# A change to a kernel

A Trainium2 kernel in raw Bass. Each change is traced through the code before it is run; then its result is given, and at the end why.

## The inputs

From the reference program:

~~~python
D_MODEL = 1024
BATCH = 1
SEQ = 256
DEPTH = 2
GRID_W = 64
CTX_LEN = 256
EPS = 1e-6
GLA_HEADS = 4
GLA_DV = D_MODEL // 2 // GLA_HEADS
GLA_DK = GLA_DV // 2
GLA_RANK = 16
GLA_NORMALIZER = 16.0
GLA_CHUNK = 64
CONV_CH = D_MODEL // 2
CONV_WIDTH = 31
ATT_HEAD_DIM = 128
ATT_HEADS = D_MODEL // ATT_HEAD_DIM
ATT_KV_HEADS = max(1, ATT_HEADS // 4)
ATT_BLOCK = 128
ROPE_THETA = 10000.0
MOE_GROUPS = 4
MOE_EXPERTS_PER_GROUP = 4
MOE_EXPERTS = MOE_GROUPS * MOE_EXPERTS_PER_GROUP
MOE_TOP_K = 2
MOE_HIDDEN = D_MODEL // 2
N_EVEN = (DEPTH + 1) // 2
N_ODD = DEPTH // 2
EVEN_SPLITS = [GLA_HEADS * GLA_DK, GLA_HEADS * GLA_DK, GLA_HEADS * GLA_DV, GLA_HEADS * GLA_DV,
               GLA_RANK, GLA_RANK, CONV_CH, CONV_CH]
EVEN_IN = int(sum(EVEN_SPLITS))
EVEN_MIX = GLA_HEADS * GLA_DV + CONV_CH
ODD_IN = (ATT_HEADS + 2 * ATT_KV_HEADS) * ATT_HEAD_DIM
ODD_MIX = ATT_HEADS * ATT_HEAD_DIM
kernel_name = "hybrid_gla_conv_gqa_hmoe_dit"
~~~

The reference program's inputs, by name, type and shape:

~~~text
x: float32 [1, 256, 1024]
c: float32 [1, 1024]
ctx: float32 [1, 256, 1024]
c_ctx: float32 [1024]
ada_w: float32 [2, 1024, 6144]
ada_b: float32 [2, 6144]
even_w_in: float32 [1, 1024, 2592]
even_dec_w_f: float32 [1, 16, 256]
even_dec_b_f: float32 [1, 256]
even_dec_w_b: float32 [1, 16, 256]
even_dec_b_b: float32 [1, 256]
even_gla_norm_g: float32 [1, 128]
even_conv_w: float32 [1, 31, 1, 512]
even_conv_b: float32 [1, 512]
even_conv_norm_g: float32 [1, 512]
even_conv_norm_b: float32 [1, 512]
even_w_out: float32 [1, 1024, 1024]
odd_w_in: float32 [1, 1024, 1536]
odd_q_norm_g: float32 [1, 128]
odd_k_norm_g: float32 [1, 128]
odd_w_out: float32 [1, 1024, 1024]
moe_w_group: float32 [2, 1024, 4]
moe_b_group: float32 [2, 4]
moe_w_router: float32 [2, 1024, 4, 4]
moe_b_router: float32 [2, 4, 4]
moe_w_gate: float32 [2, 16, 1024, 512]
moe_w_up: float32 [2, 16, 1024, 512]
moe_w_down: float32 [2, 16, 512, 1024]
final_norm_g: float32 [1024]
~~~

## The kernel

This version passes the check below. Parts that the changes do not touch are left out, as marked.

~~~python
from contextlib import ExitStack
import numpy as np
import concourse.bass as bass
from concourse import mybir
ALU = mybir.AluOpType
ACT = mybir.ActivationFunctionType
F32 = mybir.dt.float32
I32 = mybir.dt.int32
U32 = mybir.dt.uint32
AX_X = mybir.AxisListType.X
P = 128
D = 1024
KC = D // P
# ... lines 14 to 24 left out
NEXP, EPG = 16, 4
HID = 512
HC = HID // P
# ... lines 28 to 33 left out
NE = (NEXP + 1, NEXP)
# ... lines 35 to 50 left out
def constant_table():
# ... lines 52 to 63 left out
    for g, (_, a, n, scales) in enumerate(ADA_GROUPS):
# ... lines 65 to 84 left out
def moe_blocks(l):
    out = [("g", l, 0), ("u", l, 0)]
    for e in range(1, NE[l]):
        out += [("g", l, e), ("u", l, e), ("d", l, e - 1)] if e < NEXP else [("g", l, e), ("d", l, e - 1), ("u", l, e)]
    return out + [("d", l, NE[l] - 1)]
# ... lines 90 to 103 left out
def ring_places(freed, loaded, front):
    at = {b: k for k, b in enumerate(freed)}
    freed, loaded = ([b for b in blocks if b not in BESIDE] for blocks in (freed, loaded))
    slot, need = {}, {}
    for k, b in enumerate(loaded):
        slot[b] = k if k < SLOTS else slot[freed[k - SLOTS]]
        need[b] = 0 if k < SLOTS else at[freed[k - SLOTS]] + 1
# ... lines 111 to 116 left out
    for n, b in enumerate(BESIDE):
        slot[b], nth[b], need[b] = SLOTS + n, sum(c[1] <= b[1] for c in BESIDE), 0
    after = range(len(freed), len(freed) + 3)
    order = sorted(at, key=at.get)
    return [slot[b] for b in order] + [k % SLOTS for k in after], [nth[b] for b in order], [need[b] for b in order]
def hybrid_dit(nc, A, out):
    stream, loads, front = weight_stream()
    SLOT, NTH, NEED = ring_places(stream, loads, front)
    at = {b: i for i, b in enumerate(stream)}
    ctx = ExitStack()
    with ctx:
# ... lines 128 to 130 left out
        def sem(name):
            if name not in sems:
                sems[name] = ctx.enter_context(nc.semaphore(name))
            return sems[name]
        ring = sb("ring", [P, SLOTS, BW])
        xh = sb("xh", [P, 8 * D])
        gm = sb("gm", [P, 6 * D])
# ... lines 138 to 145 left out
        ps = ctx.enter_context(nc.psum_tensor("ps", [P, 8, 512], F32))
        h2_rows = nc.dram_tensor("h2_rows", (NT * P, D), F32, kind="Internal").ap()
        y_rows = nc.dram_tensor("y_rows", ((NEXP + MAXOV) * CAP[0], D), F32, kind="Internal").ap()
        x = xh[:, 0:4 * D].rearrange("p (j n) -> p j n", j=NT)
        hT = xh[:, 4 * D:8 * D].rearrange("p (c n) -> p c n", c=KC)
        hT_tail = xh[:, 6 * D:8 * D].rearrange("p (c n) -> p c n", c=KC)
        gb = gm[:, 0:4 * D].rearrange("p (k n) -> p k n", k=4)
        mla = gm[:, 4 * D:6 * D]
        beside = (xh[:, 4 * D:8 * D], xh[:, 2 * D:6 * D], gm[:, 2 * D:6 * D])
# ... lines 155 to 168 left out
        xn = view(A_R, 2, D)
        xn0 = view(A_Q, NT, D)
# ... lines 171 to 181 left out
        hflat, gflat = xh[:, 4 * D:8 * D], gm[:, 0:4 * D]
# ... lines 183 to 188 left out
        h2s, xg, xgT = view(M_H2, 2, D), view(M_XG, 2, D), view(M_XT, 2, KC, P)
        hid, hidT, yb = view(M_HID, 2, HID), view(M_HT, 2, HC, P), view(M_Y, 2, D)
        yg = [hflat[:, 0:2048].rearrange("p (k n) -> p k n", k=2), modrow, view(M_XT, 2, D), view(M_HID, 2, D)]
        last_mix = view(M_H2, 512)
        q_tok, kv_tok = view(O_Q, 2, D), view(O_KV, NT, 512)
# ... lines 194 to 223 left out
        pick = hidT[:, 0, 2, :].rearrange("p (j n) -> p j n", j=NLAT)
        count_row, place = hidT[:, 0, 3, 0:CAP[0]], hidT[:, 1, 3, 0:2 * NT]
        first_hot = view(M_HID, 2, NT * CAP[0])
        key_hit = yb[:, :, 512:1024]
# ... lines 228 to 235 left out
        def arrival(i):
            return sem(f"block_in{min(SLOT[i], SLOTS)}")
        def arrived(eng, i):
            eng.wait_ge(arrival(i), 16 * NTH[i])
        def flat(i):
            return ring[:, SLOT[i], :] if SLOT[i] < SLOTS else beside[SLOT[i] - SLOTS]
        def blk(i):
            return flat(i).rearrange("p (c n) -> p c n", c=KC)
# ... lines 244 to 247 left out
        EB = (0, NE[0])
        XGB = ((0, 0), (NE[0] - NE[0] // 2, NE[0] // 2))
        LAST = NEXP
# ... lines 251 to 260 left out
        def wait_proj(eng, u):
# ... lines 262 to 264 left out
            elif n == 3:
                eng.wait_ge(sem("block_used"), at["ein", 0, kind] + 1)
# ... lines 267 to 270 left out
        def wait_oproj(eng, u):
            if oproj_last(u):
                eng.wait_ge(sem("block_used"), at["oin", 0, {"kv": 2, "q0": 0, "q1": 1}[OUNITS[u][0]]] + 1)
            else:
                eng.wait_ge(sem("oproj"), sum(1 for v in range(u + 1) if not oproj_last(v)))
        def wait_res(eng, l, u):
            n = NT if l == 0 else NLAT
            h, j = u // n, u % n
            if j == n - 1:
                eng.wait_ge(sem("block_used"), at["eout" if l == 0 else "oout", 0, h] + 1)
            else:
                eng.wait_ge(sem("res_ps"), (0 if l == 0 else 2 * (NT - 1)) + (n - 1) * h + j + 1)
        def wait_expert(eng, kind, l, e):
            if isinstance(e, int):
                if e < 0:
                    l, e = l - 1, e + NE[0]
                if l < 0:
                    return
                eng.wait_ge(sem("block_used"), at[kind, l, e] + 1)
            else:
                eng.wait_ge(sem("block_used"), 3 * e + (at[kind, l, 2] - 5))
        OV_XGT, OV_GU, OV_SILU, OV_HID, OV_HIDT, OV_D, OV_Y, OV_MIX = range(1, 9)
        OV_STEPS = (OV_Y, OV_MIX)
        OV_PLACE = (at["d", 0, LAST], at["d", 1, NEXP - 1] + 1)
        def xgt_copy(l, p, k):
            n = CAP[l]
            if l == 1:
# ... lines 298 to 304 stand in the diff
        def narrow(l, e):
            return l == 0 and isinstance(e, int) and e == LAST
        def hid_width(l):
            return 3 * P if l == 0 else HID // 2
        def y_copy(p, k):
            n = (512, 256)[k]
            return yb[:, p, 512 * k:512 * k + n], ps[:, 5 + k, 0:n]
        def store_y(tile, p, done):
            to = y_rows.rearrange("(t s) n -> t s n", s=CAP[0])[tile, :, :]
            nc.scalar.dma_start(to[:, 0:768], yb[0:CAP[0], p, 0:768]).then_inc(done, 16)
            nc.scalar.dma_start(to[:, 768:D].rearrange("(g q) n -> q g n", g=3),
                                yb[CAP[0]:P, p, 0:768].rearrange("q (g n) -> q g n", g=3)).then_inc(done, 16)
        def y_free(eng, e, p):
            if not (isinstance(e, int) and e < 2):
                eng.wait_ge(sem(f"y_stored{p}"), 16 * e - 16 * p)
        GATE_BANK = {(0, 2): (0, 2), (0, 5): (5, 7), (1, 2): (5, 6), (1, 5): (7, 1)}
        FIRST_IDX_BANK = (0, 4)
        H2_BANK = ((2, 4, 2, 6), (2, 2))
        def gate_unit(l, s, r, h):
            return (4 * (s // 3) + 2 * r + h) if l == 0 else 8 + 2 * (s // 3) + h
        def gate_slot(l, s, r):
            return (2 * (s // 3) + r) if l == 0 else s // 3
        MOD_AT = {(0, 0): (0, 4, 0), (0, 1): (KC * 4, 8, 2), (1, 0): (KC * 12, 12, 0), (1, 1): (KC * 12, 12, 6)}
        def mod(l, w, scale, c, r):
            o, n, first = MOD_AT[l, w]
            k = o + n * c + first + 2 * scale + r
# ... lines 331 to 334 left out
        def ada_last(g, h):
            l, a, n, _ = ADA_GROUPS[g]
            return at["ada", l, 2 * (a + n - 1) + h]
        def xn_of(k):
            return view(O_O, 2, D) if k == 2 else xn
# ... lines 340 to 350 left out
        def _(sp):
# ... lines 352 to 364 left out
            def expert_src(kind, l, e):
                if kind == "d":
                    return A["moe_w_down"][l, e, :, :].rearrange("(p c) n -> p (c n)", c=HC)
                return A["moe_w_gate" if kind == "g" else "moe_w_up"][l, e, :, :].rearrange(
                    "(p c) n -> p (c n)", c=KC)
            def load(i, s, wide=None):
                if NEED[i]:
                    sp.wait_ge(sem("block_used"), NEED[i])
                sp.dma_start(blk(i) if wide is None else wide, s).then_inc(arrival(i), 16)
            sp.dma_start(c_cols[:, 0, :], A["c"].rearrange("a (p c) -> p (a c)", c=KC)).then_inc(sem("c_in"), 16)
            sp.dma_start(c_cols[:, 1, :], A["c_ctx"].rearrange("(p c) -> p c", c=KC)).then_inc(sem("c_in"), 16)
            sp.dma_start(cst[:, :], A["consts"]).then_inc(sem("consts_in"), 16)
            def moe_stream(l):
                def expert_load(kind, e, to=None):
                    to = e if to is None else to
                    load(at[kind, l, to], expert_src(kind, l, e), wide=flat(at[kind, l, to]))
                for kind, e in [("g", 0), ("u", 0), ("g", 1), ("u", 1)]:
                    expert_load(kind, e)
                if l == 1:
                    sp.wait_ge(sem("block_used"), at["oin", 0, 1] + 1)
                    expert_load("g", 2)
                    sp.wait_ge(sem("q_rot"), 3)
                    expert_load("u", 2)
                expert_load("d", 0)
                if l == 0:
                    expert_load("g", 2)
                    sp.wait_ge(sem("h2_ps"), NT)
                    expert_load("u", 2)
                for kind, e in [("d", 1), ("g", 3), ("u", 3), ("d", 2), ("g", 4), ("u", 4)]:
                    expert_load(kind, e)
                if l == 1:
                    expert_load("d", 3)
                turn = [("d", 3), ("g", 5), ("u", 5), ("d", 4), ("g", 6), ("u", 6)]
                with sp.Fori(0, NEXP // 2 - 3) as t:
                    for kind, e in turn if l == 0 else turn[1:] + [("d", 5)]:
                        i = at[kind, l, e]
                        sp.wait_ge(sem("block_used"), NEED[i] + SLOTS * t)
                        sp.dma_start(flat(i), expert_src(kind, l, 2 * t + e)).then_inc(arrival(i), 16)
                if l == 0:
                    sp.wait_ge(sem("routed"), 1)
                    extra = sp.value_load(ov_e[:, 0:1], min_val=0, max_val=NEXP - 1)
                    for kind, e in [("d", NEXP - 3), ("g", NEXP - 1), ("u", NEXP - 1), ("d", NEXP - 2)]:
                        expert_load(kind, e)
                    expert_load("g", extra, LAST)
                    expert_load("d", NEXP - 1)
                    expert_load("u", extra, LAST)
# ... lines 411 to 418 stand in the diff
                sp.wait_ge(sem("routed"), l + 1)
                n = sp.value_load(ov_n, min_val=0, max_val=MAXOV)
                with sp.If(n > first):
                    with sp.Fori(first, n) as t:
                        e = sp.value_load(ov_e[:, bass.ds(t, 1)], min_val=0, max_val=NEXP - 1)
                        for k, kind in enumerate("gud"):
                            sp.wait_ge(sem("block_used"), i0 + k - SLOTS + 1)
                            sp.dma_start(flat(i0 + k), expert_src(kind, l, e))\
                              .then_inc(sem(f"ov_weights{l}"), 16)
                        sp.wait_ge(sem(f"ov_step{l}"), OV_STEPS[l] * (t - first) + OV_D)
                        sp.sem_inc(sem("waits_passed"), 1)
            for b in loads[:front]:
                load(at[b], src(b))
            for b in stream[front:at[("g", 0, 0)]]:
                load(at[b], src(b))
            moe_stream(0)
            for b in stream[at[("d", 0, LAST)] + 1:at[("g", 1, 0)]]:
                if b == ("oin", 0, 2):
                    for p in range(2):
                        sp.wait_ge(sem(f"y_stored{p}"), 256)
                if b == ("oout", 0, 0):
                    sp.wait_ge(sem(f"yg_in{NT - 1}"), 32)
                load(at[b], src(b))
            moe_stream(1)
            overflow_stream(1)
            sp.wait_ge(sem("out_stored"), 16 * NLAT)
        @block.tensor
        def _(pe):
            def mm(o, l, r, start=True, stop=True):
                return nc.tensor.matmul(o, l, r, start=start, stop=stop)
            def ada_block(g, n):
                l, a, _, _ = ADA_GROUPS[g]
                i = at["ada", l, 2 * a + n]
# ... lines 452 to 461 left out
                m.then_inc(sem("block_used"), 1)
            def ada_turn(g, bank):
                pe.wait_ge(sem("ada_added"), 2 * g + 2)
                w = 2 * ADA_GROUPS[g][2]
                for c in range(KC):
                    dims = modrow_of(g)[:, c * P:(c + 1) * P] if g == 0 else modrow_of(g)[:, c::KC]
                    m = mm(ps[:, bank, w * c:w * c + w], dims, cst[:, C_SEL:C_SEL + w])
                m.then_inc(sem("mod_cols"), 1)
            def gate_broadcast(l, s):
                col = C_SEL + 2 * (s - ADA_GROUPS[l + 1][1])
                for r in ((0, 1) if l == 0 else (0,)):
                    for h in range(2):
# ... lines 474 to 476 left out
                        mm(ps[:, GATE_BANK[l, s][h], :], cst[:, col + r:col + r + 1].to_broadcast([P, P]),
                           modrow_of(l + 1)[:, h * 512:(h + 1) * 512]).then_inc(sem("gate_rows"), 1)
            def first_norm():
# ... lines 480 to 483 left out
                def turned(c, bank):
                    for j in range(NT):
                        m = nc.tensor.transpose(ps[:, bank, j * P:(j + 1) * P], xn0[:, j, c * P:(c + 1) * P], ident)
# ... lines 487 to 533 left out
            def conv_sum(k, b):
# ... lines 535 to 538 left out
                for i in range(NPT):
                    m = mm(ps[:, b, :], ones, mix[:, 4 + i, :] if k == 0 else sq4[:, i, :], i == 0, i == NPT - 1)
                m.then_inc(sem("cn_sum"), 1)
            def conv_params():
                pe.wait_ge(sem("small_in"), 16 * N_SMALL)
                for i in range(NPT):
                    m = mm(ps[:, 4, 64 * i:64 * i + 35], par_rows[:, i * P:(i + 1) * P], cst[0:35, C_ID:C_ID + 35])
                m.then_inc(sem("par_ps"), 1)
            def gate_lines():
                pe.wait_ge(sem("z_ready"), 2)
                pe.wait_ge(sem("par_taken"), 1)
                for j in range(NT):
                    mm(ps[:, 4 + j, :], z_all[:, j * P:(j + 1) * P], dec_w).then_inc(sem("gate_lin"), 1)
            def cumulate():
                pe.wait_ge(sem("la_ready"), NT)
                for pt in range(2):
                    for d in range(2):
                        for j in range(NT):
                            m = mm(ps[:, 4 + 2 * pt + d, j * P:(j + 1) * P],
# ... lines 558 to 560 left out
            def project(kind, n):
# ... lines 562 to 568 left out
                if kind == "z":
                    pe.wait_ge(sem("small_in"), 16 * N_SMALL)
                    for c in range(KC):
                        m = mm(ps[0:32, b, :], w_z[:, c, :], hT[:, c, :], c == 0, c == KC - 1)
                    m.then_inc(sem("proj"), 1)
                    return None
                i = at[("ein", 0, kind)]
                if n == 0:
                    arrived(pe, i)
                for c in range(KC):
                    if u == 0:
                        pe.wait_ge(sem("hT0_dve" if c % 2 else "hT0_act"), c // 2 + 1)
                    if kind == "v":
                        m = mm(ps[:, b, :], hT[:, c, n * P:(n + 1) * P], blk(i)[:, c, :], c == 0, c == KC - 1)
                    else:
                        m = mm(ps[:, b, :], blk(i)[:, c, n * P:(n + 1) * P], hT[:, c, :], c == 0, c == KC - 1)
                m.then_inc(sem("block_used" if n == 3 else "proj"), 1)
# ... lines 586 to 621 left out
            def square_sums(heads):
                for h in heads:
                    pe.wait_ge(sem("o_taken"), h + 1)
                    mm(ps[:, O_BANK[h // 2][h % 2], :], ones, (qT if h % 2 == 0 else kT)[:, h // 2, :])\
                        .then_inc(sem("o_sumsq"), 1)
            def gla():
# ... lines 628 to 634 left out
                def scores(pt):
                    pe.wait_ge(sem("qk_ready"), 4 * pt + 4)
                    for d in range(2):
                        for j in range(NT):
                            for hh in range(2):
                                lo = 64 * hh
                                m = mm(ps[:, ATT_BANK[pt][2 * hh + d], j * P:(j + 1) * P],
# ... lines 642 to 644 left out
                def chunk_sums(pt, d):
                    for n in range(NCH):
                        lo = CHUNK * (n % 2)
                        for hh in range(2):
                            m = mm(ps[64 * hh:64 * hh + 64, KV_BANK[pt][d][n % 2], (n // 2) * P:(n // 2 + 1) * P],
# ... lines 650 to 704 left out
            def out_proj(l, blocks, operand, n_tiles, base):
                for h in range(2):
                    i = blocks[h]
                    arrived(pe, i)
                    for j in range(n_tiles):
# ... lines 710 to 712 left out
                        for c in range(KC):
                            m = mm(ps[:, u % 4, :], operand(c, j), blk(i)[:, c, :], c == 0, c == KC - 1)
                        m.then_inc(sem("block_used" if j == n_tiles - 1 else "res_ps"), 1)
                        if h == 1:
                            beside_out(l, j)
            def even_out():
                pe.wait_ge(sem("conv_ready"), NPT)
                pe.wait_ge(sem("gate_taken"), 4)
                i = at["eout", 0, 0]
                arrived(pe, i)
                for c in (4, 5, 6, 7, 0, 1, 2, 3):
# ... lines 724 to 727 left out
                    for j in range(NT):
                        m = nc.tensor.matmul(ps[:, j, :], mix[:, c, j * P:(j + 1) * P], blk(i)[:, c, :], start=(c == 4),
                                             stop=(c == 3), skip_group_check=True)
                        if c == 3:
                            m.then_inc(sem("block_used" if j == NT - 1 else "res_ps"), 1)
                    if c == 4:
                        square_sums((2, 3))
                i = at["eout", 0, 1]
                arrived(pe, i)
                for j in range(NT):
                    pe.wait_ge(sem("res_taken"), j + 1)
                    for c in range(KC):
                        m = mm(ps[:, j, :], mix[:, c, j * P:(j + 1) * P], blk(i)[:, c, :], c == 0, c == KC - 1)
                    m.then_inc(sem("block_used" if j == NT - 1 else "res_ps"), 1)
                    beside_out(0, j)
            def rows_and_router(l):
# ... lines 744 to 755 left out
                def expert_sums(tiles):
                    for j in tiles:
                        m = mm(ps[:, 1, 32 * j:32 * j + 20], logitsT[:, j * P:(j + 1) * P], cst[:, C_SUM:C_SUM + 20])
# ... lines 759 to 776 left out
                mm(ps[:, 1, 384:512], ones, cst[:, C_TRI:C_TRI + P])
# ... lines 778 to 792 left out
                else:
                    for e in range(2):
                        pe.wait_ge(sem("picked"), e + 1)
                        for j in range(NT):
                            m = mm(ps[0:CAP[0], FIRST_IDX_BANK[e], 0:1], first_hot[:, e, j * CAP[0]:(j + 1) * CAP[0]],
# ... lines 798 to 802 left out
                for k in range(2 * n):
                    m = mm(ps[:, IDX_BANK[l], 0:NTL], slot_hot[:, k, :], tile_hot[:, k * NTL:(k + 1) * NTL],
# ... lines 805 to 809 left out
            def do_product(l, p, up, w):
                bank = 1 if up else 0
                for c in range(KC):
                    if l == 0:
                        for g in range(3):
                            m = mm(ps[32 * g:32 * g + 32, bank, 0:3 * P], xgT[:, p, c, 32 * g:32 * g + 32],
                                   w[:, c, 0:3 * P], c == 0, c == KC - 1)
                        for g in range(3):
                            m = nc.tensor.matmul(ps[96:128, bank, g * P:(g + 1) * P], xgT[:, p, c, 32 * g:32 * g + 32],
# ... lines 819 to 822 left out
                    for g in range(2):
                        m = mm(ps[64 * g:64 * g + 64, bank, 0:256], xgT[:, p, c, 0:64],
                               wv[:, :, 2 * g:2 * g + 2], c == 0, c == KC - 1)
                return m
            def narrow_product(p, up, w):
                for c in range(KC):
                    for q in range(4):
                        m = mm(ps[32 * q:32 * q + 32, int(up), 0:P], xgT[:, p, c, 0:NARROW],
                               w[:, c, q * P:(q + 1) * P], c == 0, c == KC - 1)
                return m
            def narrow_down(p, w):
                for c in range(HC):
                    for q in range(4):
                        m = mm(ps[32 * q:32 * q + 32, 5, 0:256], hidT[:, p, c, 0:NARROW],
                               w[:, c, 256 * q:256 * q + 256], c == 0, c == HC - 1)
                return m
            def do_down(l, p, w):
                if l == 0:
                    def tokens(g, c):
                        return hidT[:, p, c, 32 * g:32 * g + 32]
                    for c in range(HC):
                        for g in range(3):
                            mm(ps[32 * g:32 * g + 32, 5, :], tokens(g, c), w[:, c, 0:512], c == 0, c == HC - 1)
                        for g in range(2):
                            nc.tensor.matmul(ps[96:128, 5, 256 * g:256 * g + 256], tokens(g, c), w[:, c, 768:D],
                                             start=c == 0 and g == 0, stop=c == HC - 1 and g == 1,
                                             skip_group_check=True)
                    for c in range(HC):
                        for g in range(3):
# ... lines 852 to 862 stand in the diff
                    for j in range(NLAT):
                        m = mm(ps[:, 2, CAP[1] * c:CAP[1] * (c + 1)], h2s[:, j, c * P:(c + 1) * P], pick[:, j, :],
                               j == 0, j == NLAT - 1)
                m.then_inc(sem("xgT_ps"), 1)
            def first_xt():
                pe.wait_ge(sem("xg_in0"), 16)
                for c in range(KC):
                    m = nc.tensor.transpose(ps[:, 3 + c // 4, (c % 4) * CAP[0]:(c % 4 + 1) * CAP[0]],
                                            xg[0:CAP[0], 0, c * P:(c + 1) * P], ident[0:CAP[0], 0:CAP[0]])
                m.then_inc(sem("xgT_ps"), 1)
            def gate_up(l, e, p, i, t, up):
                pe.wait_ge(arrival(i), 16 * NTH[i] + 16 * t)
                if not up:
                    if isinstance(e, int) and e == 0:
                        pe.wait_ge(sem("xgT_act"), l + 1)
                    if l == 0 or not (isinstance(e, int) and e == 0):
                        pe.wait_ge(sem("xgT_dve"), EB[l] + e + 1 - l)
                if not (isinstance(e, int) and e == 0 and l == 0):
                    pe.wait_ge(sem("hid_ready" if up else "silu_done"), EB[l] + e)
                if narrow(l, e):
                    narrow_product(p, up, blk(i)).then_inc(sem("block_used"), 1)
                else:
                    do_product(l, p, up, blk(i)).then_inc(sem("block_used"), 1)
            def down(l, e, p, i, t):
                pe.wait_ge(arrival(i), 16 * NTH[i] + 16 * t)
                pe.wait_ge(sem("hidT_ready"), EB[l] + e + 1)
                if not (isinstance(e, int) and e == 0):
                    if l == 0:
                        pe.wait_ge(sem("y_act"), e)
                    pe.wait_ge(sem("y_dve"), EB[l] + e)
                wd = flat(i).rearrange("p (c n) -> p c n", c=HC)
                if narrow(l, e):
                    narrow_down(p, wd).then_inc(sem("block_used"), 1)
                else:
                    do_down(l, p, wd).then_inc(sem("block_used"), 1)
            def do_mix(p):
                for j in range(NLAT):
                    for h in range(2):
                        m = nc.tensor.matmul(acc(j, h), mixw[64 * h:64 * h + 64, p, j * P:(j + 1) * P],
                                             yb[64 * h:64 * h + 64, p, 0:512], start=False, stop=True, skip_group_check=True)
                return m
            def mix_in(e, p):
                pe.wait_ge(sem("y_dve"), EB[1] + e + 1)
                do_mix(p).then_inc(sem("mixed"), 1)
            def key_spread():
                pe.wait_ge(sem("mix_src"), 2)
                pe.wait_ge(sem("hid_ready"), EB[1] + 1)
                mm(ps[:, 1, :], ones, key_diag[:, 0:4, :].rearrange("p a b -> p (a b)"))
                mm(ps[:, 3, :], ones, key_diag[:, 4:8, :].rearrange("p a b -> p (a b)")).then_inc(sem("mix_src_ps"), 1)
            def last_turned():
                pe.wait_ge(sem("mix_src"), 1)
                for j in range(NT):
                    for q in range(4):
                        m = mm(ps[32 * q:32 * q + 32, 7, j * P:(j + 1) * P], last_hot[:, j, :], ident)
                m.then_inc(sem("mix_src_ps"), 1)
            def mix_rows(j):
                if j == 0:
                    pe.wait_ge(sem("y_dve"), NE[0])
# ... lines 921 to 923 left out
                for half in range(2):
                    if half:
                        pe.wait_ge(sem("mixed"), 2 * j + 1)
                    for q in (half, 2 + half):
                        part = slice(32 * q, 32 * q + 32)
                        m = mm(ps[:, b + q // 2, 256 * half:256 * half + 256], last_mix[part, cols], yb[part, 0, 0:256])
                    m.then_inc(sem("mixed"), 1)
            def experts(l):
# ... lines 932 to 935 left out
                gate_up(l, 0, 0, at["g", l, 0], 0, False)
                if l == 0:
                    pe.wait_ge(sem("gate_taken"), 12)
                gate_up(l, 0, 0, at["u", l, 0], 0, True)
                if l == 0:
                    last_turned()
                else:
                    key_spread()
                def step(e, p, i, t):
                    gate_up(l, e, p, i, t, False)
                    if isinstance(e, int) and e == 1:
                        pe.wait_ge(sem("mix_src_taken"), 1 + 2 * l)
                    elif l == 1:
                        mix_in(e - 2, p)
                    gate_up(l, e, p, i + 1, t, True)
                    down(l, e - 1, 1 - p, i + 2, t)
                step(1, 1, at["g", l, 1], 0)
                step(2, 0, at["g", l, 2], 0)
                step(3, 1, at["g", l, 3], 0)
                with pe.Fori(0, NEXP // 2 - 3) as t:
                    step(2 * t + 4, 0, at["g", l, 4], t)
                    step(2 * t + 5, 1, at["g", l, 5], t)
                step(NEXP - 2, 0, at["g", l, NEXP - 2], 0)
                n = pe.value_load(ov_n, min_val=0, max_val=MAXOV)
                step(NEXP - 1, 1, at["g", l, NEXP - 1], 0)
                if l == 0:
                    gate_up(0, LAST, 0, at["g", 0, LAST], 0, False)
# ... lines 963 to 973 stand in the diff
                i0, b = OV_PLACE[l], 1 - l
                first = 1 - l
                if l == 1:
                    pe.wait_ge(sem("mixed"), 2 * NT + NEXP)
                with pe.If(n > first):
                    if l == 0:
                        pe.wait_ge(sem("hid_ready"), NE[0])
                        pe.wait_ge(sem("y_act"), NEXP)
                        pe.wait_ge(sem("y_dve"), NEXP)
                    with pe.Fori(first, n) as k:
                        t = k - first
                        pe.wait_ge(sem(f"ov_step{l}"), OV_STEPS[l] * t + OV_XGT)
                        pe.wait_ge(sem(f"ov_weights{l}"), 48 * t + 48)
                        do_product(l, b, False, blk(i0))
                        do_product(l, b, True, blk(i0 + 1)).then_inc(sem(f"ov_step{l}"), 1)
                        pe.wait_ge(sem(f"ov_step{l}"), OV_STEPS[l] * t + OV_HIDT)
                        wd = flat(i0 + 2).rearrange("p (c n) -> p c n", c=HC)
                        do_down(l, b, wd).then_inc(sem(f"ov_step{l}"), 1)
                        if l == 0:
                            pe.wait_ge(sem("ov_step0"), OV_Y * t + OV_Y)
                        if l == 1:
                            pe.wait_ge(sem("ov_step1"), OV_MIX * t + OV_Y)
                            do_mix(0).then_inc(sem("ov_step1"), 1)
                            pe.wait_ge(sem("ov_step1"), OV_MIX * t + OV_MIX)
                if l == 1:
# ... lines 999 to 1005 left out
            def odd_mixer():
# ... lines 1007 to 1009 left out
                for u, (kind, j) in enumerate(OUNITS):
# ... lines 1011 to 1013 left out
                    i = at["oin", 0, {"kv": 2, "q0": 0, "q1": 1}[kind]]
# ... lines 1015 to 1018 left out
                    for c in range(KC):
                        m = mm(ps[:, u % 2, :], hT[:, c, j * P:(j + 1) * P], blk(i)[:, c, :], c == 0, c == KC - 1)
                    m.then_inc(sem("block_used" if oproj_last(u) else "oproj"), 1)
# ... lines 1022 to 1038 left out
                def score(u):
# ... lines 1040 to 1042 left out
                    mm(ps[:, u % 3, :], qhT[:, h, j * P:(j + 1) * P], khT[:, h // 4, :]).then_inc(sem("score_ps"), 1)
# ... lines 1044 to 1092 left out
            out_proj(1, [at["oout", 0, 0], at["oout", 0, 1]], lambda c, j: ohT[:, c, j * P:(j + 1) * P], NLAT, 2 * NT)
# ... lines 1094 to 1096 left out
        def _(act):
# ... lines 1098 to 1103 left out
            def gates(l, sections=(2, 5)):
                for s in sections:
                    for r in ((0, 1) if l == 0 else (0,)):
                        for h in range(2):
                            act.wait_ge(sem("gate_rows"), gate_unit(l, s, r, h) + 1)
                            to, bank = gb[:, gate_slot(l, s, r), h * 512:(h + 1) * 512], GATE_BANK[l, s][h]
                            if (l, s) == (1, 5):
                                A_(gb[64 * h:64 * h + 64, 1, 0:512], ps[64 * h:64 * h + 64, bank, :], ACT.Copy)\
                                    .then_inc(sem("gate_taken"), 1)
                            else:
                                A_(to, ps[:, bank, :], ACT.Copy).then_inc(sem("gate_taken"), 1)
            def mod_taken(g, bank):
                act.wait_ge(sem("mod_cols"), g + 1)
                o, w = MOD_AT[ADA_GROUPS[g][0], (0, 1, 0)[g]][:2]
                A_(modT[:, o:o + KC * w], ps[:, bank, 0:KC * w], ACT.Copy).then_inc(sem("mod_taken"), 1)
# ... lines 1119 to 1139 left out
            def modulated(l, w, j, bank):
                q = NBASE[NORM[l, w][0]] + j
                act.wait_ge(sem("xnT"), 2 * q + 1)
                for cc in range(4):
                    r = 0 if j < NLAT else 1
                    ins = A_((hT if w == 0 else h_tail(l))[:, cc, j * P:(j + 1) * P], ps[:, bank, cc * P:(cc + 1) * P], ACT.Identity,
# ... lines 1146 to 1184 left out
            def silu(l, e, p):
                wait_expert(act, "g", l, e)
                if not (isinstance(e, int) and e < 2 and l == 0):
                    act.wait_ge(sem("hidT_ready"), EB[l] + e - 1)
                hw = P if narrow(l, e) else hid_width(l)
                A_(hid[:, p, 0:hw], ps[:, 0, 0:hw], ACT.Silu).then_inc(sem("silu_done"), 1)
            def y_half(e, p):
# ... lines 1192 to 1195 left out
                act.wait_ge(sem("y_dve"), e + 1)
# ... lines 1197 to 1202 left out
            def experts(l):
# ... lines 1204 to 1218 left out
                if l == 0:
                    step(LAST, 0)
# ... lines 1221 to 1344 left out
            def odd_mixer():
# ... lines 1346 to 1354 left out
                for u, (kind, j) in enumerate(OUNITS):
# ... lines 1356 to 1433 left out
            for j in range(NLAT):
                act.wait_ge(sem("sq_done"), SQBASE[3] + NLAT + j)
                A_(hflat[:, (2 + j) * D:(3 + j) * D], ps[:, 4 + 2 * j:6 + 2 * j, :].rearrange("p a b -> p (a b)"), ACT.Square,
# ... lines 1437 to 1443 left out
        def _(dve):
# ... lines 1445 to 1450 left out
            def ada_added(g):
# ... lines 1452 to 1454 left out
                for h in range(2):
                    dve.wait_ge(sem("block_used"), ada_last(g, h) + 1)
# ... lines 1457 to 1464 left out
            def first_norm():
                dve.wait_ge(sem("sq_done"), NT)
                mean_square(NT, D, MS[0])
# ... lines 1468 to 1480 left out
            def modulated(l, w, j, bank):
# ... lines 1482 to 1484 left out
                for cc in range(4):
                    ins = V.tensor_scalar((hT if w == 0 else h_tail(l))[:, 4 + cc, j * P:(j + 1) * P], ps[:, bank, cc * P:(cc + 1) * P],
                                          mod(l, w, 1, 4 + cc, r), mod(l, w, 0, 4 + cc, r), ALU.mult, ALU.add)
                ins.then_inc(sem("hT_dve"), 1)
            def combined_norm():
# ... lines 1490 to 1499 left out
                def gated(j):
                    slot = 2 + (0 if j < NLAT else 1)
                    link(V.tensor_tensor(yg[j][:, 0, :], yg[j][:, 0, :], gb[:, slot, :], ALU.mult))
# ... lines 1503 to 1522 left out
            def row_norm(k, j):
                dve.wait_ge(sem("sq_done"), SQBASE[k] + j + 1)
                V.tensor_scalar(ss[:, 8 + j:9 + j], ss[:, j:j + 1], 1.0 / D, EPS, ALU.mult, ALU.add)\
# ... lines 1526 to 1532 left out
            def router(l):
# ... lines 1534 to 1583 left out
                for k, o in enumerate(("oh1", "oh2")):
# ... lines 1585 to 1652 left out
            def weights_and_overflow(l):
# ... lines 1654 to 1664 left out
                if l == 0:
# ... lines 1666 to 1668 left out
                    V.tensor_scalar(last_w, R["tile"], float(LAST), None, ALU.is_equal)
                    link(V.tensor_scalar(not_now, R["tile"], float(EARLY), None, ALU.is_ge))
                    link(V.scalar_tensor_tensor(posy_early, not_now, 4096.0, R["py"], ALU.mult, ALU.add))
# ... lines 1672 to 1685 left out
                    link(V.tensor_tensor(b[:, d:16], a[:, d:16], a[:, 0:16 - d], ALU.add))
                    a, b = b, a
                link(V.tensor_copy(ov_n, a[0:1, 15:16]))
                tv = ov_t[0:1, 0:16 * MAXOV].rearrange("p (i k) -> p i k", k=16)
                te = ov_t[0:1, 16 * MAXOV:17 * MAXOV]
                link(V.tensor_tensor(tv, a[0:1, :].unsqueeze(1).to_broadcast([1, MAXOV, 16]),
                                     cst[0:1, C_E:C_E + MAXOV].unsqueeze(2).to_broadcast([1, MAXOV, 16]), ALU.is_le))
                link(V.tensor_reduce(te, tv, AX_X, ALU.add))
                link(V.tensor_scalar(te, te, float(NEXP - 1), None, ALU.min))
                V.tensor_copy(ov_e, te).then_inc(sem("routed"), 1)
                if l == 1:
                    link(V.tensor_copy(key_cols[:, 4:8].rearrange("p (k j) -> p k j", k=2),
                                       sm[:, 0:8].rearrange("p (k j) -> p k j", k=2)[:, :, 0:n]))
                    for b in range(2):
                        dve.wait_ge(sem(f"h2_stored{b}"), 8 * (NT + NLAT))
                    V.tensor_tensor(key_diag, ident.unsqueeze(1).to_broadcast([P, 8, P]),
                                    key_cols.unsqueeze(2).to_broadcast([P, 8, P]), ALU.mult).then_inc(sem("mix_src"), 1)
            def mix_weights(e, p):
                first = isinstance(e, int) and e < 2
                if not first:
                    dve.wait_ge(sem("mixed"), 2 * NT + e - 1)
                do_mix_weights(e, p)
            def do_mix_weights(e, p):
                col = slot_col[:, e:e + 1] if isinstance(e, int) else slot_col[:, bass.ds(e, 1)]
                V.scalar_tensor_tensor(key_hit[:, p, :], key_rows[:, 0:4, :].rearrange("p a b -> p (a b)"), col,
                                       key_rows[:, 4:8, :].rearrange("p a b -> p (a b)"), ALU.is_equal, ALU.mult)\
# ... lines 1712 to 1719 stand in the diff
            def do_rows_turned(l, p, n):
                for g in range(n // 32):
                    slots = slice(32 * g, 32 * g + 32)
                    for q in range(4):
                        m = V.transpose(xgT[32 * q:32 * q + 32, p, :, slots],
                                        xg[slots, p, :].rearrange("s (c q i) -> s q c i", c=KC, q=4)[:, q, :, :])
                return m
            def narrow_hidden_t(p):
                for q in range(4):
                    part = slice(32 * q, 32 * q + 32)
                    m = V.transpose(hidT[part, p, :, 0:NARROW], hid[part, p, 0:P].rearrange("s (i c) -> s c i", c=HC))
                return m
            def do_hidden_t(l, p):
                if l == 0:
                    for r in range(3):
                        cols = hid[32 * r:32 * r + 32, p, 0:3 * P].rearrange("s (q i c) -> s q c i", q=3, c=HC)
                        for q in range(3):
                            V.transpose(hidT[32 * q:32 * q + 32, p, :, 32 * r:32 * r + 32], cols[:, q, :, :])
                    for g in range(3):
                        m = V.transpose(hidT[96:P, p, :, 32 * g:32 * g + 32],
                                        hid[96:P, p, g * P:(g + 1) * P].rearrange("s (i c) -> s c i", c=HC))
                    return m
                for r in range(4):
                    cols = hid[32 * r:32 * r + 32, p, 0:256].rearrange("s (q i c) -> s q c i", q=4, c=2)
                    for q in range(4):
                        m = V.transpose(hidT[32 * q:32 * q + 32, p, 0:2, 32 * r:32 * r + 32], cols[:, q, :, :])
                return m
            def rows_turned(l, e, p):
                dve.wait_ge(sem(f"xg_in{p}"), 16 * (XGB[l][p] + 1 - l * (1 - p)) + 8 * (e - p))
                wait_expert(dve, "u", l, e - 2)
                do_rows_turned(l, p, NARROW if narrow(l, e) else CAP[l]).then_inc(sem("xgT_dve"), 1)
            def hidden(l, e, p):
                dve.wait_ge(sem("silu_done"), EB[l] + e + 1)
                wait_expert(dve, "u", l, e)
                hw = P if narrow(l, e) else hid_width(l)
                V.tensor_tensor(hid[:, p, 0:hw], hid[:, p, 0:hw], ps[:, 1, 0:hw], ALU.mult).then_inc(sem("hid_ready"), 1)
            def hidden_t(l, e, p):
                dve.wait_ge(sem("hid_ready"), EB[l] + e + 1)
                wait_expert(dve, "d", l, e - 2)
                if narrow(l, e):
                    narrow_hidden_t(p).then_inc(sem("hidT_ready"), 1)
                else:
                    do_hidden_t(l, p).then_inc(sem("hidT_ready"), 1)
            def y_half(l, e, p):
                wait_expert(dve, "d", l, e)
                if l == 0:
                    y_free(dve, e, p)
                    to, src = (yb[:, p, 0:256], ps[:, 5, 0:256]) if narrow(l, e) else y_copy(p, 1)
                    V.tensor_copy(to, src).then_inc(sem("y_dve"), 1)
# ... lines 1769 to 1775 stand in the diff
                weights_and_overflow(l)
                rows_turned(l, 1, 1)
                hidden(l, 0, 0)
                hidden_t(l, 0, 0)
                if l == 1:
                    dve.wait_ge(sem("mix_src_ps"), 2)
                    for k, b in enumerate((1, 3)):
                        V.tensor_copy(key_rows[:, 4 * k:4 * k + 4, :].rearrange("p a n -> p (a n)"), ps[:, b, :])\
                            .then_inc(sem("mix_src_taken"), 1)
                    dve.wait_ge(sem("mix_src_taken"), 3)
                def step(e, p, last=False):
                    if l == 1:
                        mix_weights(e - 1, 1 - p)
                    if not last:
                        rows_turned(l, e + 1, 1 - p)
                    hidden(l, e, p)
                    hidden_t(l, e, p)
                    y_half(l, e - 1, 1 - p)
                step(1, 1)
                with dve.Fori(0, NEXP // 2 - 2) as t:
                    step(2 * t + 2, 0)
                    step(2 * t + 3, 1)
                step(NEXP - 2, 0)
                n = dve.value_load(ov_n, min_val=0, max_val=MAXOV)
                step(NEXP - 1, 1, last=l == 1)
                if l == 0:
                    y_half(0, NEXP - 1, 1)
                    hidden(0, LAST, 0)
                    hidden_t(0, LAST, 0)
                    overflow(0, n)
                e = NE[l] - 1
# ... lines 1807 to 1811 left out
            def overflow(l, n):
                first, b = 1 - l, 1 - l
                with dve.If(n > first):
                    with dve.Fori(first, n) as k:
# ... lines 1816 to 1828 left out
                        else:
                            dve.wait_ge(sem("mixed"), 2 * NT + NEXP)
                            do_mix_weights(k + NEXP, 0)
                            gated_y(0).then_inc(sem("ov_step1"), 1)
                            dve.wait_ge(sem("ov_step1"), OV_MIX * t + OV_MIX)
            def residual(l, n_tiles, base):
                for h in range(2):
                    for j in range(n_tiles):
# ... lines 1837 to 1841 left out
                        V.tensor_tensor(res[:, u % 2, :], ps[:, u % 4, :], gb[:, slot, h * 512:(h + 1) * 512], ALU.mult)\
# ... lines 1843 to 1901 left out
            def decayed(pt):
                for d in range(2):
                    for k, (dst, src) in enumerate(((q_t[pt], qT), (k_t[pt], kT))):
# ... lines 1905 to 1994 left out
            def odd_mixer():
                dve.wait_ge(sem("small_in"), 16 * N_SMALL + 32)
                dve.wait_ge(sem("k_sq"), 1)
                heads_norm(kv_tok[:, :, 0:256].rearrange("p j (h k) -> p j h k", h=KV), gb[:, 3, P:2 * P], NT, KV, MS_HEADS)
# ... lines 1999 to 2005 left out
                heads_norm(qh.rearrange("p j (h k) -> p j h k", h=4), gb[:, 3, 0:P], NLAT, 4, MS_HEADS + 1)
# ... lines 2007 to 2014 left out
                free = [xh[:, 6 * D + 512 * k:6 * D + 512 * k + 512] for k in range(4)]
# ... lines 2016 to 2018 left out
                def second_weighted(j):
                    link(V.tensor_tensor(qh2_heads[:, j], qh2_heads[:, j], gb[:, 3, 0:P].unsqueeze(1).to_broadcast([P, 4, HD]),
# ... lines 2021 to 2063 left out
            for j in range(NLAT):
                dve.wait_ge(sem("sq_done"), SQBASE[3] + NLAT + j + 1)
                V.tensor_scalar(ss[:, 8 + j:9 + j], ss[:, j:j + 1], 1.0 / D, EPS, ALU.mult, ALU.add)\
# ... lines 2067 to 2069 left out
                V.scalar_tensor_tensor(x[:, j, :], ps[:, 4 + 2 * j:6 + 2 * j, :].rearrange("p a b -> p (a b)"),
                                       rstd[:, j:j + 1], gb[:, 0, :], ALU.mult, ALU.mult).then_inc(sem("final_ready"), 1)
        @block.gpsimd
        def _(pool):
# ... lines 2074 to 2079 left out
            def ada_bias(g):
# ... lines 2081 to 2089 left out
                for r in range(2):
                    pool.dma_start(modrow[r:2 * n:2, g % 2, :], A["ada_b"][l, a * D:(a + n) * D].rearrange("(s n) -> s n", n=D))\
# ... lines 2092 to 2108 left out
            def gather(l, e, p):
                if l == 0 and isinstance(e, int) and e == 1:
                    pool.wait_ge(sem("idx_ready"), 2)
                if not (isinstance(e, int) and e < 2):
                    pool.wait_ge(sem("xgT_dve"), EB[l] + e - 1 - l)
                ex = e if isinstance(e, int) else bass.ds(e, 1)
                G.tensor_copy(idxc[0:CAP[l], p:p + 1], idx[0:CAP[l], e:e + 1] if isinstance(e, int) else idx[0:CAP[l], ex])\
                    .then_inc(sem("idx_col"), 1)
                pool.wait_ge(sem("idx_col"), EB[l] + e + 1 - l)
# ... lines 2118 to 2122 left out
            def overflow(l):
                first = 1 - l
                n = pool.value_load(ov_n, min_val=0, max_val=MAXOV)
                with pool.If(n > first):
                    if l == 0:
                        pool.wait_ge(sem("xg_in1"), 16 * XGB[1][1])
                        pool.wait_ge(sem("idx_col"), NE[0])
                    else:
                        pool.wait_ge(sem("xg_in0"), 16 * (XGB[1][0] + NEXP // 2 - 1))
                    pool.wait_ge(sem("xgT_dve"), EB[l] + NEXP - l)
# ... lines 2133 to 2158 left out
            def y_gathered():
                for p in range(2):
                    pool.wait_ge(sem(f"y_stored{p}"), 256)
                for j in range(NT):
                    if j < 2:
                        pool.wait_ge(sem(f"yg_in{j}"), 32)
                    else:
                        pool.wait_ge(sem("block_used"), at["u" if j == 2 else "d", 0, LAST] + 1)
# ... lines 2167 to 2187 left out
            def gathers(l):
# ... lines 2189 to 2196 left out
                if l == 0:
                    gather(0, LAST, 0)
                    pool.wait_ge(sem("block_used"), at["u", 0, 2] + 1)
# ... lines 2200 to 2207 left out
            for dst, src in ((gb[:, 3, 0:P], A["odd_q_norm_g"].to_broadcast([P, P])),
                             (gb[:, 3, P:2 * P], A["odd_k_norm_g"].to_broadcast([P, P]))):
# ... lines 2210 to 2215 left out
            pool.dma_start(gb[:, 0, :], A["final_norm_g"].rearrange("(a n) -> a n", a=1).to_broadcast([P, D]))\
# ... lines 2217 to 2222 left out
def kernel(**inputs):
# ... lines 2224 to 2231 left out
    out = nc.dram_tensor("out_0", (1, 256, D), F32, kind="ExternalOutput").ap()
# ... lines 2233 to 2235 left out
~~~

## The check

Each version is built for the chip and then run in the instruction-level simulator with its race detector on. The run must end, and the outputs must be finite and agree with the reference within bounds. A version can fail by a data race, a semaphore race, a deadlock, NaN or inf, wrong values, a read of memory that it has not written, or a refusal by the build. The simulator fills memory that was never written with NaN and refuses most reads of bytes that still belong to an earlier tile. The race detector takes semaphore waits and drains, with what follows from them, as order. Queue order serves between TensorE's matmuls and transposes, except in the row-tile case below; on another engine it does not order a compute instruction's write after an earlier compute instruction's read, whatever the distance. It also counts as data races, when nothing orders them, two engines on one PSUM bank and 32-partition quadrant, reads included; two matmuls from different row tiles of one tiling mode into one bank and quadrant; and two Pool instructions in which different Q7 cores both read or both write the same 16 partitions, the cores being counted from each operand's start partition. A wait on an engine's compute instruction covers its earlier compute instructions. Most reads of SBUF or PSUM bytes last written under another tensor's name are refused, padding included.

## Change 1, to the kernel above

~~~diff
--- before.py
+++ after.py
@@ -298,7 +298,7 @@
                 return xgT[:, p, :, 0:n], ps[:, 2, :].rearrange("p (c n) -> p c n", c=KC)
             return (xgT[:, p, 4 * k:4 * k + 4, 0:n],
                     ps[:, 3 + k, 0:4 * n].rearrange("p (c n) -> p c n", c=4))
-        Y_BANK = 3
+        Y_BANK, LAST_Y_BANK = 3, 2
         IDX_BANK = (0, 3)
         def acc(j, h):
             return ps[:, 4 + 2 * j + h, :]
@@ -411,8 +411,13 @@
                     overflow_stream(0)
                     expert_load("d", extra, LAST)
                 else:
-                    for kind, e in [("g", NEXP - 1), ("u", NEXP - 1), ("d", NEXP - 2), ("d", NEXP - 1)]:
+                    for kind, e in [("g", NEXP - 1), ("u", NEXP - 1), ("d", NEXP - 2)]:
                         expert_load(kind, e)
+                    i = at["d", 1, NEXP - 1]
+                    sp.wait_ge(sem("block_used"), NEED[i])
+                    for h, done in enumerate((arrival(at["g", 1, NEXP - 1]), arrival(i))):
+                        sp.dma_start(flat(i)[:, 2 * D * h:2 * D * h + 2 * D],
+                                     expert_src("d", 1, NEXP - 1)[:, 2 * D * h:2 * D * h + 2 * D]).then_inc(done, 16)
             def overflow_stream(l):
                 i0 = OV_PLACE[l]
                 first = 1 - l
@@ -852,11 +857,22 @@
                             mm(ps[32 * g:32 * g + 32, 6, 0:256], tokens(g, c), w[:, c, 512:768], c == 0, c == HC - 1)
                         m = mm(ps[96:128, 6, 0:256], tokens(2, c), w[:, c, 768:D], c == 0, c == HC - 1)
                     return m
-                for c in range(HC):
+                down_half(p, w, 0, Y_BANK)
+                return down_half(p, w, 1, Y_BANK)
+            def down_half(p, w, k, bank):
+                for c in (2 * k, 2 * k + 1):
                     for h in range(2):
-                        m = mm(ps[64 * h:64 * h + 64, Y_BANK, :], hidT[:, p, c % 2, 64 * (c // 2):64 * (c // 2) + 64],
+                        m = mm(ps[64 * h:64 * h + 64, bank, :], hidT[:, p, c % 2, 64 * (c // 2):64 * (c // 2) + 64],
                                w[:, c, h * 512:(h + 1) * 512], c == 0, c == HC - 1)
                 return m
+            def last_down():
+                i, g = at["d", 1, NEXP - 1], at["g", 1, NEXP - 1]
+                w = flat(i).rearrange("p (c n) -> p c n", c=HC)
+                pe.wait_ge(sem("hidT_ready"), EB[1] + NEXP)
+                pe.wait_ge(arrival(g), 16 * NTH[g] + 16)
+                down_half(1, w, 0, LAST_Y_BANK)
+                pe.wait_ge(arrival(i), 16 * NTH[i])
+                down_half(1, w, 1, LAST_Y_BANK).then_inc(sem("block_used"), 1)
             def first_picked():
                 pe.wait_ge(sem("picked"), 3)
                 for c in range(KC):
@@ -963,11 +979,11 @@
                     down(0, NEXP - 1, 1, at["d", 0, NEXP - 1], 0)
                     gate_up(0, LAST, 0, at["u", 0, LAST], 0, True)
                     overflow(0, n)
-                e = NE[l] - 1
-                if l == 1:
+                if l == 0:
+                    down(0, LAST, 0, at["d", 0, LAST], 0)
+                else:
+                    last_down()
                     mix_in(NEXP - 2, 0)
-                down(l, e, e % 2, at["d", l, e], 0)
-                if l == 1:
                     mix_in(NEXP - 1, 1)
                     overflow(1, n)
             def overflow(l, n):
@@ -1712,8 +1728,8 @@
                     .then_inc(sem("key_hit"), 1)
                 dve.wait_ge(sem("key_hit"), e + 1)
                 return V.tensor_tensor(mixw[:, p, :], key_hit[:, p, 0:256], key_hit[:, p, 256:512], ALU.add)
-            def gated_y(p):
-                return V.tensor_tensor(yb[:, p, 0:512], ps[:, Y_BANK, :], gb[:, 1, 0:512], ALU.mult)
+            def gated_y(p, bank=Y_BANK):
+                return V.tensor_tensor(yb[:, p, 0:512], ps[:, bank, :], gb[:, 1, 0:512], ALU.mult)
             def first_xgt():
                 dve.wait_ge(sem("xgT_ps"), 1)
                 V.tensor_copy(*xgt_copy(0, 0, 1)).then_inc(sem("xgT_dve"), 1)
@@ -1769,7 +1785,7 @@
                 else:
                     if not (isinstance(e, int) and e < 2):
                         dve.wait_ge(sem("mixed"), 2 * NT + e - 1)
-                    gated_y(p).then_inc(sem("y_dve"), 1)
+                    gated_y(p, LAST_Y_BANK if isinstance(e, int) and e == NEXP - 1 else Y_BANK).then_inc(sem("y_dve"), 1)
             def experts(l):
                 if l == 0:
                     first_xgt()
~~~

### Trace

1. Hunks in order.
 - Constants: `Y_BANK, LAST_Y_BANK = 3, 2` names PSUM bank 2.
 - `moe_stream(1)`: the load of ("d",1,15) becomes two DMAs of 2*D columns each. The first increments `arrival(at["g",1,15])`, the second `arrival(at["d",1,15])`.
 - `do_down`, layer 1: split into `down_half` k = 0 and 1, with a bank argument. `last_down` is new: it reads hidT p=1 and writes bank 2, with waits on `hidT_ready` and both arrivals, then `block_used`.
 - `experts` on PE: layer 1 runs `last_down` before `mix_in(14, 0)`; layer 0 keeps its `down`.
 - `gated_y` takes a bank, and `y_half` passes bank 2 for e = 15.

2. Does bank 2 exist in the scope that uses it, and does 3 stay put? `LAST_Y_BANK` is defined beside `Y_BANK` in the outer function, before the engine blocks. Ordinary layer 1 products call `down_half(p, w, 0, Y_BANK)` and then k = 1, so c runs 0,1,2,3 as before. Start is at c == 0 and stop at c == 3, for each 64-partition half. The accumulation flags are unchanged.

3. Do the two DMA halves cover what `down_half` reads? `flat(i).rearrange("p (c n) -> p c n", c=HC)` with HC = 4 and n = 1024 puts c = 0,1 in columns 0:2048 and c = 2,3 in 2048:4096. The halves are `2*D*h : 2*D*h + 2*D`, the same split, and the source is sliced alike. k = 0 needs the first DMA, k = 1 the second. Coverage is exact.

4. How many slots has the ring? In the `Fori` six blocks are loaded per trip, with `NEED[i] + SLOTS * t`, and the PE waits `16 * NTH[i] + 16 * t`. One arrival per semaphore per trip and six `block_used` increments per trip both give SLOTS = 6, although its definition is left out.

5. When may ("d",1,15) be issued? `need[b] = at[freed[k - SLOTS]] + 1`. The layer 1 order of use, from `moe_blocks` with NE[1] = 16, ends: g13, u13, d12, g14, u14, d13, g15, u15, d14, d15. The loads end in that order too. BESIDE blocks are removed from both lists, so counting back from the end holds.
 - g15 is fourth from the end; six earlier is g13. It is issued once g13 is used.
 - u15 follows u13, d14 follows d12.
 - d15 is last; six earlier is g14. NEED = at[g14] + 1.
So both halves of d15 are issued when the PE has finished g14, while u14 and d13 still lie ahead of g15.

6. Is the g15 load known to be complete by then? On SP the sequence is: wait for g13, DMA g15 into its slot with +16 on `arrival(g15)`; wait u13, DMA u15; wait d12, DMA d14; wait g14, then DMA of d15's first half with +16 on the same `arrival(g15)`. No SP wait mentions that arrival. The PE's wait for g15 is in `gate_up(l, 15, 1, ...)`, `pe.wait_ge(arrival(i), 16 * NTH[i] + 16 * t)` with t = 0, after the u14 and d13 products. `block_used` at at[g14] + 1 therefore says nothing of g15.

7. What can meet that wait? Take N = NTH[g15]. Before g15's DMA the semaphore stands at 16(N-1). The g15 DMA adds 16, and the first half of d15 adds another 16, both possibly in flight. The PE waits for 16N. Eight increments of each would satisfy it with g15 half landed. Does sharing the SP queue forbid that? The Trainium skill's DMA page says it does not: completion is not FIFO per issuing engine, and two DMAs in flight on one semaphore can let a wait pass early; it asks for one semaphore per in-flight slot. The skill even reports stale reads from this pattern. The check counts only waits and drains as order here, so the wait for g15 can be met by different increments.

8. Was this safe before? Each slot semaphore received its next load only after `block_used` of the previous occupant, and that increment follows the PE's own wait on the arrival. The first half of d15 breaks this: it goes to g15's semaphore without waiting for g15's use. Its own slot, g14's, is rightly guarded. The second half uses `arrival(i)` of that slot, whose earlier wait (g14) is behind `NEED`, so that one is ordered.

9. Is the later wait sound? `pe.wait_ge(arrival(g), 16 * NTH[g] + 16)` needs both 16s complete. No other load follows on that semaphore: `overflow_stream(1)` uses `ov_weights1`. The last wait closes; only the earlier one at 16N is exposed.

10. Can bank 2 collide? The printed layer 1 use is `first_picked` into `ps[:, 2, ...]`, copied by `xgt_copy` on ACT and DVE; `gate_up` for e = 0 waits `xgT_act` and later ones wait `xgT_dve`. Long before e = 15 those reads are waited for. `do_product` uses banks 0 and 1, `acc` 4 to 7, overflow's `do_down` bank 3. No conflict is visible, though some lines are left out.

11. Does dropping `y_dve` from the last down lose anything? That wait kept bank 3 from being overwritten while y of e = 14 was read. Bank 2 removes the need. `mix_in(14, 0)` still waits `y_dve >= EB[1] + 15`, and overflow writes bank 3 only after mix 15.

12. Can the reorder deadlock? `last_down` needs `hidT_ready >= EB[1] + 16`. DVE's `step(15, 1, last=True)` gives `hidden_t` before `y_half(14)`, needing d13 and `mixed` 2*NT + 13 for `mix_weights(14)`. Mix 12 runs before u14 and mix 13 before u15, so these come earlier on PE. Then y 14, mix 14 (2*NT + 15), and y 15's wait of 2*NT + 14 is already met. The order advances.

13. Forecast. Bank, columns, flags and progress close. What stands is the shared semaphore: the PE's wait for g15 at 16N against unordered increments of g15's DMA and d15's first half. It follows from the wait graph on every schedule, so a semaphore race is the expected first failure. A data race on g15's bytes would be its consequence. The remaining doubt is whether the detector gives credit to two DMAs from one SP queue.

Verdict before the run: it fails with a semaphore race (chance of passing: 13 in 100).

### Result

The version failed with a semaphore race.

~~~text
SemaphoreRace: PE (I-3757) waits for semaphore $102 block_in2 >= 368, which can be met by SP (I-381) (incremented it to 368) and also by SP (I-387) (incremented it to 384): on hardware the wait may pass after either.
~~~

## Trying a fix

Step 7 found it: 368 is 16N of `block_in2`, N = 23; I-381 loads g15, I-387 d15's first half. That half needs another semaphore, and the build has none to spare. `block_in{SLOTS}`, which counts the `BESIDE` loads, is likely idle by then: they appear to be g2 and u2.

~~~diff
--- before.py
+++ after.py
@@ -416,5 +416,5 @@
                     i = at["d", 1, NEXP - 1]
                     sp.wait_ge(sem("block_used"), NEED[i])
-                    for h, done in enumerate((arrival(at["g", 1, NEXP - 1]), arrival(i))):
+                    for h, done in enumerate((sem(f"block_in{SLOTS}"), arrival(i))):
                         sp.dma_start(flat(i)[:, 2 * D * h:2 * D * h + 2 * D],
                                      expert_src("d", 1, NEXP - 1)[:, 2 * D * h:2 * D * h + 2 * D]).then_inc(done, 16)
@@ -867,8 +867,8 @@
                 return m
             def last_down():
-                i, g = at["d", 1, NEXP - 1], at["g", 1, NEXP - 1]
+                i = at["d", 1, NEXP - 1]
                 w = flat(i).rearrange("p (c n) -> p c n", c=HC)
                 pe.wait_ge(sem("hidT_ready"), EB[1] + NEXP)
-                pe.wait_ge(arrival(g), 16 * NTH[g] + 16)
+                pe.wait_ge(sem(f"block_in{SLOTS}"), 16 * len(BESIDE) + 16)
                 down_half(1, w, 0, LAST_Y_BANK)
                 pe.wait_ge(arrival(i), 16 * NTH[i])
~~~

The wait for 368 is left with the g15 load alone. Every `BESIDE` load adds 16, so the new wait for 16 * len(BESIDE) + 16 needs them all and the half block. SP issues that half after PE has used g14, hence after PE's earlier waits on this semaphore. The count rests on the left-out `BESIDE` list: a block in it that is loaded twice or not at all would break it. No semaphore is added. Chance of passing: 88 in 100.

The patched version passed the check.

The pass confirms the cause and the count 16 * len(BESIDE) + 16, and the patch cures the fault (it was not run on a chip). The waits of g15 and of the first half are apart; the early issue and the two halves stay, and nothing is given up. That the build has no semaphore to spare is shown by no printed run. That g2 and u2 are the `BESIDE` blocks was a guess at a left-out list. The printed `beside` tuple has three regions, one for each entry of that list that is loaded, so the list cannot hold both blocks of both layers.

## Why change 1 failed

The rule is the Trainium skill's, on its DMA page: two DMAs in flight on one semaphore let a wait pass early, with stale reads seen on trn2. In the passing kernel a ring slot's next load waited for `block_used` of its previous occupant, which followed PE's own arrival wait. A chip could multiply part-landed g15 weights (not run).

The trace in hindsight. The forecast was right. Step 7 decided it, with steps 5 and 6 on when d15 is issued.

Step 10 is false in "The printed layer 1 use is `first_picked`": `score` writes `ps[:, u % 3, :]` and layer 1's `out_proj` writes `ps[:, u % 4, :]`, so bank 2 serves there too, earlier. Also false is "on ACT and DVE": DVE's `first_xgt` runs under `if l == 0` and copies `xgt_copy(0, 0, 1)`, bank 4. The ACT copy is left out.

Step 4 inferred six slots without the definition, as it said. The message settles step 13's doubt: the shared SP queue earned no credit. The patched version keeps bank 2 and the new order and passes, which leaves no checker objection there.

To carry over. When a DMA is given another load's arrival semaphore, check that the consumer's earlier wait on that semaphore has passed, or that the loads which that wait counts have completed, before the DMA is issued. A guard on the destination slot alone does not show either, nor does sharing a queue.
